# A change to a kernel

A Trainium2 kernel in raw Bass. Each change is traced through the code before it is run; then its result is given, and at the end why.

## The inputs

From the reference program:

~~~python
D_MODEL = 2048
BATCH = 1
SEQ = 512
DEPTH = 1
DEC_BATCH = 8
DEC_SEQ = 8
PAST_LEN = 4096
PAGE_SIZE = 128
N_META = 16
MIX_W = D_MODEL
RET_HEADS = 4
RET_DK = (MIX_W // 2) // RET_HEADS
RET_DV = (MIX_W // 2) // RET_HEADS
RET_CHUNK = 128
RET_THETA = 10000.0
SWA_HD = 64
SWA_HEADS = (MIX_W // 2) // SWA_HD
SWA_KV_HEADS = 2
SWA_GROUP = SWA_HEADS // SWA_KV_HEADS
WINDOW = 128
BUF_LEN = min(WINDOW, PAST_LEN)
ROPE_THETA = 500000.0
ROT_DIM = SWA_HD // 4
FFN_HIDDEN = -(-8 * D_MODEL // (3 * 256)) * 256
ALPHA = (2.0 * DEPTH) ** 0.25
BETA = (8.0 * DEPTH) ** -0.25
LN_EPS = 1e-5
NEG_INF = -1e30
PROJ_SIZES = (RET_HEADS * RET_DK, RET_HEADS * RET_DK, RET_HEADS * RET_DV, RET_HEADS * RET_DV,
              SWA_HEADS * SWA_HD, SWA_KV_HEADS * SWA_HD, SWA_KV_HEADS * SWA_HD)
PROJ_W = sum(PROJ_SIZES)
kernel_name = "hymba_retention_swa_sink_deepnorm_step"
_drawn_inputs = setup_inputs
def setup_inputs(seed: int = 0) -> dict:
    key = jax.random.key(seed)
    ks = jax.random.split(key, 20)
    f32 = jnp.float32
    nrm = lambda k, shape, s: jax.random.normal(k, shape, f32) * s
    return {
        "x_prompt": nrm(ks[0], (BATCH, SEQ, D_MODEL), 1.0),
        "x_sample": nrm(ks[1], (DEC_BATCH, DEC_SEQ, D_MODEL), 1.0),
        "state_ret": nrm(ks[2], (DEPTH, DEC_BATCH, RET_HEADS, RET_DK, RET_DV), 0.5),
        "cache_swa_k": nrm(ks[3], (DEPTH, DEC_BATCH, BUF_LEN, SWA_KV_HEADS, SWA_HD), 1.0),
        "cache_swa_v": nrm(ks[4], (DEPTH, DEC_BATCH, BUF_LEN, SWA_KV_HEADS, SWA_HD), 1.0),
        "meta_tokens": nrm(ks[5], (N_META, D_MODEL), 1.0),
        "ln_emb_g": 1.0 + nrm(ks[6], (D_MODEL,), 0.02),
        "ln_emb_b": nrm(ks[7], (D_MODEL,), 0.02),
        "w_in": nrm(ks[8], (DEPTH, D_MODEL, PROJ_W), D_MODEL ** -0.5),
        "w_out": nrm(ks[9], (DEPTH, MIX_W, D_MODEL), BETA * MIX_W ** -0.5),
        "swa_sinks": nrm(ks[10], (DEPTH, SWA_HEADS), 0.5),
        "ln_mix_g": 1.0 + nrm(ks[11], (DEPTH, D_MODEL), 0.02),
        "ln_mix_b": nrm(ks[12], (DEPTH, D_MODEL), 0.02),
        "w_ffn_gate": nrm(ks[13], (DEPTH, D_MODEL, FFN_HIDDEN), D_MODEL ** -0.5),
        "w_ffn_up": nrm(ks[14], (DEPTH, D_MODEL, FFN_HIDDEN), D_MODEL ** -0.5),
        "w_ffn_down": nrm(ks[15], (DEPTH, FFN_HIDDEN, D_MODEL), BETA * FFN_HIDDEN ** -0.5),
        "ln_ffn_g": 1.0 + nrm(ks[16], (DEPTH, D_MODEL), 0.02),
        "ln_ffn_b": nrm(ks[17], (DEPTH, D_MODEL), 0.02),
    }
def setup_inputs(seed=0):
    import zlib
    import numpy as np
    out = dict(_drawn_inputs(seed))
    spreads = {}
    factors = {'swa_sinks': 8.0,
     'ln_mix_g': 2.794,
     'ln_mix_b': 2.792,
     'ln_ffn_g': 2.906,
     'ln_ffn_b': 2.826}
    for name, (base, spread) in spreads.items():
        noise = np.random.default_rng([zlib.crc32(name.encode()), seed]).standard_normal(out[name].shape)
        drawn = base * np.exp(spread * noise) if base else spread * noise
        out[name] = __import__('jax').numpy.asarray(drawn.astype(out[name].dtype))
    for name, factor in factors.items():
        out[name] = (out[name] * factor).astype(out[name].dtype)
    return out
~~~

## The kernel

This version passes the check below. Parts that the changes do not touch are left out, as marked.

~~~python
from contextlib import ExitStack, contextmanager
import numpy as np
import concourse.bass as bass
from concourse import mybir
F32 = mybir.dt.float32
F32R = mybir.dt.float32r
ALU = mybir.AluOpType
ACT = mybir.ActivationFunctionType
AX_X = mybir.AxisListType.X
P = 128
D = 2048
SEQ, N_META = 512, 16
DEC_B, DEC_T = 8, 8
PAST = 4096
HEADS, DK = 4, 256
HD, WINDOW, ROT = 64, 128, 16
FFN = 5632
LN_EPS = 1e-5
ALPHA = 2.0 ** 0.25
TP = N_META + SEQ
TS = DEC_B * DEC_T
T = TP + TS
NT = T // 2
M0 = N_META
TL = T - M0
NL = TL // 2
KT = D // P
KP = 4
# ... lines 29 to 34 left out
CHUNKS = [(0, N_META)] + [(N_META + 128 * c, 128) for c in range(4)] + [(TP, TS)]
# ... lines 36 to 43 left out
PER_HEAD = 2 + 3 * NO
SAMPLE_STEPS = 12
GB = DEC_B // 2
# ... lines 47 to 52 stand in the diff
DOWN_LOOPS = 4
POOL_ROWS = 6
CACHE_SLOTS = 3
def shape_constants():
# ... lines 57 to 61 left out
    half = ROT // 2
# ... lines 63 to 97 left out
    neg = f(-1e30)
# ... lines 99 to 115 left out
        self.eng, self.sem, self.base, self.n = eng, sem, 0, 0
    def link(self, ins, met=None):
# ... lines 118 to 131 left out
def hymba_step_kernel(nc, I, O):
    with ExitStack() as ctx:
        RB = KT * T * 4
        R0, R1, R2, R3, R4 = (n * RB for n in range(5))
# ... lines 136 to 138 left out
        def at(name, shape, off, dt=F32):
            return nc.alloc_sbuf_tensor_at(name, shape, dt, offset=base + off)
# ... lines 141 to 150 left out
        yb = at("yb", [P, KT, T], R1)[:, :, M0:T]
# ... lines 152 to 159 left out
        small = keep("small", [P, 160])
# ... lines 161 to 215 left out
        ptn = sp("ptn", [TS, 2, P])
        os_ = sp("os_", [P, 8, TS])
        osm = sp("osm", [P, 8, TS])
# ... lines 219 to 228 stand in the diff
        mean = ta("mean", [P, TL])
        T_OFF = ta.off
        ones = ta("ones", [P, P])
        shift = ta("shift", [P, TL])
        acc_s = ta("acc_s", [P, TL])
        acc_q = ta("acc_q", [P, TL])
        msq = at("msq", [P, TL], R0)
        cg = at("cg", [P, 2, TL], R5)
        cu = at("cu", [P, 2, TL], R5 + 2 * TL * 4)
# ... lines 238 to 240 left out
        W_OFF = (END - UNIT) // 32 * 32
        unit_raw = [at("unit_raw0", [P, 2, HK, 2 * P], W_OFF),
                    at("unit_raw1", [P, 2, HK, 2 * P], 4 * OPB)]
        SLOTS_AT = (R2 + 10 * OPB, R1 + RB // 2, R1 + RB // 2 + 2 * SLOT)
        uh = [at(f"uh{i}", [P, HK, P], o, F32R) for i, o in enumerate(SLOTS_AT)]
        ul = [at(f"ul{i}", [P, HK, P], o + SLOT, F32R) for i, o in enumerate(SLOTS_AT)]
        assert 4 * OPB + UNIT <= R1 + RB // 2 and R1 + RB // 2 + 4 * SLOT <= R2
        assert R2 + 10 * OPB + 2 * SLOT <= R4 + 3 * SLOTS * PIECE and T_OFF + 2 * SLOT + 512 <= W_OFF
        DRING = KP * P * SLOTS * 4
        raw_d = at("raw_d", [P, SLOTS, KP, P], W_OFF)
# ... lines 251 to 262 stand in the diff
        h_dram = nc.dram_tensor("h_dram", (D, TL), F32).ap()
        f_dram = nc.dram_tensor("f_dram", (FFN, TL), F32).ap()
        G = ctx.enter_context(nc.psum_tensor("G", [P, 2, 2, 512], F32))
        A = ctx.enter_context(nc.psum_tensor("A", [P, 4, 512], F32))
        def gt(par):
            return G[:, par, :, 0:NT]
        def gl(par):
            return G[:, par, :, 0:NL]
        def halves(ap):
            return ap.rearrange("p (h t) -> p h t", h=2)
        def f32(ap):
            return ap.bitcast(F32)
        def sem(name):
            return ctx.enter_context(nc.semaphore(name))
# ... lines 277 to 280 left out
        g_free = [sem(f"g_free{i}") for i in range(2)]
# ... lines 282 to 285 left out
        piece_used = sem("piece_used")
# ... lines 287 to 371 left out
        var_ready = sem("var_ready")
        dev_ready = sem("dev_ready")
        centred = sem("centred")
# ... lines 375 to 380 stand in the diff
        unit_in = [sem(f"unit_in{i}") for i in range(2)]
        w_sum = sem("w_sum")
        unit_hi = sem("unit_hi")
        unit_lo = sem("unit_lo")
        product_done = sem("product_done")
# ... lines 386 to 389 left out
        f_out = sem("f_out")
# ... lines 391 to 402 left out
        B_SWA = RET_BLOCKS * HEADS
        B_OUT = B_SWA + 10
        B_FFN = B_OUT + KT
        DN = KT // KP
        B_LAST = B_FFN + (GROUPS - 1) * DN
        U_IN = KT // 2
        U_OUT = U_IN + B_OUT // 2
# ... lines 410 to 417 stand in the diff
        TT = [(128 * i, 128) for i in range(4)] + [(SEQ, TS)]
        def ret_cols(h):
            return [V_COL + h * DK, V_COL + 128 + h * DK, K_COL + h * DK, K_COL + 128 + h * DK,
# ... lines 421 to 425 left out
        def wait_apart(eng, s, count, met=vec_ready, n=1):
            if isinstance(count, int):
                eng.wait_ge(s, count)
                return
            count = eng.to_reg(count)
# ... lines 431 to 439 stand in the diff
            def pieces(b, src, col):
                for q in range(SLOTS):
                    wait_apart(sp_, piece_lo, b * 4 + (q + 1), piece_lo, 4)
                    sp_.dma_start(raw[:, q], src[q * 512:(q + 1) * 512, bass.ds(col, P)].rearrange(
                        "(k p) n -> p k n", p=P)).then_inc(raw_in[q], 16)
            def out_pieces(b, i, half):
                for q in range(SLOTS):
                    wait_apart(sp_, piece_lo, b * 4 + (q + 1), piece_lo, 4)
# ... lines 448 to 450 left out
            def down(b, g, rb):
                for q in range(SLOTS):
                    sp_.wait_ge(piece_lo, b * 4 + (q + 1))
                    sp_.dma_start(raw_d[:, q], w_down[bass.ds(g * 512, 512), bass.ds(rb * 512 + q * P, P)].rearrange(
                        "(k p) n -> p k n", p=P)).then_inc(raw_in[q], 16)
# ... lines 456 to 462 stand in the diff
                for z, col in enumerate(ret_cols(h)):
                    pieces(h * RET_BLOCKS + z, w_in, col)
            pieces(B_SWA, w_in, SK_COL)
            pieces(B_SWA + 1, w_in, SV_COL)
            with sp_.Fori(0, 8) as j:
                pieces(j + (B_SWA + 2), w_in, j * P + SQ_COL)
# ... lines 469 to 486 stand in the diff
            with sp_.Fori(1, GROUPS) as g:
                with sp_.Fori(0, DN) as rb_:
                    down(g * DN + (rb_ + B_FFN), g, rb_)
            for tt, (t0, n) in enumerate(TT):
                sp_.wait_ge(y_done, tt + 1)
                dst = O["y_s"].rearrange("b t d -> (b t) d") if tt == 4 else O["y_p"][0, t0:t0 + n, :]
                sp_.dma_start(dst, yo[0:n, tt, :]).then_inc(y_out, 16)
            sp_.wait_ge(y_out, 16 * len(TT))
        @block.tensor
        def _(pe):
            def piece(b, q, par, use, hi, lo, first=False, ks=(0, KP), t0=0):
                nt = NT if t0 == 0 else NL
                if ks[0] == 0:
                    pe.wait_ge(piece_lo, b * 4 + (q + 5))
                    if q == 0 and not first:
                        pe.wait_ge(g_free[par], use)
                if first:
                    pe.wait_ge(x_lo, KP * q + ks[1])
                for k in range(*ks):
                    kk = KP * q + k
                    for w, x, one in ((wh, hi, kk == 0), (wh, lo, False), (wl, hi, False)):
                        for n in range(2):
                            mm = pe.matmul(G[:, par, n, 0:nt], w[:, q, k, :], x[:, kk, t0 + n * nt:t0 + (n + 1) * nt],
# ... lines 510 to 512 left out
            def down(b, gs, use, qs_=range(SLOTS)):
                for q in qs_:
                    pe.wait_ge(piece_lo, b * 4 + (q + 5))
                    pe.wait_ge(g_free[q % 2], use + q // 2)
                    for n in range(2):
                        for k in range(KP):
                            for w, x, one in ((wh_d, fh, k == 0), (wh_d, fl, False), (wl_d, fh, False)):
                                mm = pe.matmul(G[:, q % 2, n, 0:NL], w[:, q, k, :], x[gs][:, k, n * NL:(n + 1) * NL],
                                               start=one, stop=(k == KP - 1 and w is wl_d))
                    mm.then_inc(piece_used, 1)
            def out_piece(b, q, use, half, ks=(0, KP)):
# ... lines 524 to 527 left out
                for k in range(*ks):
                    kk = half * (KT // 2) + q % 2 * KP + k
                    for w, x, one in ((wh, mh, q % 2 == 0 and k == 0), (wh, ml, False), (wl, mh, False)):
                        for n in range(2):
                            mm = pe.matmul(G[:, q // 2, n, 0:NL], w[:, q, k, :], x[:, kk, M0 + n * NL:M0 + (n + 1) * NL],
# ... lines 533 to 539 left out
            for k in range(KT):
                if k >= 2:
                    pe.wait_ge(g_free[k % 2], k // 2)
                for c, n in enumerate(IN_TILES):
                    if k == 0:
                        pe.wait_ge(in_normed, c + 1)
                    bank, col = (k % 2 * 2 + c // 3, c % 3 * 128)
# ... lines 547 to 770 left out
            def cache_logits(b):
# ... lines 772 to 776 left out
                for kv in range(2):
# ... lines 778 to 780 left out
                    mm = pe.matmul(A[r, 1, P:P + TS], q_b, k2[r, kv, TP:T], start=True, stop=True)
# ... lines 782 to 788 left out
            def cache_weigh(b):
                pe.wait_ge(c_kept, b + 1)
                for kv in range(2):
# ... lines 792 to 795 left out
                    mm = pe.matmul(o, v_tok[0:TS, 5, r], ptn[:, b % 2, r], start=False, stop=(b == DEC_B - 1),
# ... lines 797 to 813 left out
            def column_sums(x, bank=0):
                for n in range(2):
                    mm = pe.matmul(A[:, bank + n, 0:NL], ones[:, :], x[:, n * NL:(n + 1) * NL], start=True, stop=True)
                return mm
            pe.wait_ge(osm_lo, 1)
            for q in range(SLOTS):
                out_piece(B_OUT + KT // 2, q, U_OUT2, 1)
                if q == 0:
                    pe.wait_ge(ones_ready, 3)
                    column_sums(yb[:, 0, :]).then_inc(shift_part, 1)
            with pe.Fori(1, KT // 2) as i:
                for q in range(SLOTS):
                    out_piece(i + (B_OUT + KT // 2), q, i + U_OUT2, 1)
            pe.wait_ge(shift_ready, 1)
            pe.wait_ge(sum_done, KT + 1)
# ... lines 829 to 839 stand in the diff
                elif j == 4:
                    pe.wait_ge(part_kept, u * 3 + 2)
                elif j == 6:
                    pe.wait_ge(block_done, u * 4 + 1)
                bank = (G[:, 0, 0, 0:NL], G[:, 0, 1, 0:NL], G[:, 1, 0, 0:NL], G[:, 1, 1, 0:NL]) if par == 0 else \
                    tuple(A[:, i, 0:NL] for i in range(4))
                out = bank[(0, 1, 0, 2, 0, 3, 1)[j]]
                one = j in (0, 1, 3, 5)
                xh_, xl_ = ops_hl[j]
                for k in range(HK):
                    for n, (w, x) in enumerate(((uh, xh_), (uh, xl_), (ul, xh_))):
# ... lines 851 to 864 stand in the diff
                    down(g * DN + (r + B_FFN), gs, (g * DN + r) * 2 + U_FFN)
            pe.wait_ge(block_done, 4 * (UNITS - 1))
            pe.wait_ge(f_lo, KP)
            for r in range(DN):
                down(B_FFN + r, 0, U_FFN + 2 * r)
            with pe.Fori(0, DOWN_LOOPS) as i:
                downs(i * 2 + 1, 1)
                downs(i * 2 + 2, 0)
            pe.wait_ge(f_lo, KP * (GROUPS - 1))
            with pe.Fori(0, DN) as r:
                down(r + (B_LAST - DN), 1, r * 2 + (U_LAST - 2 * DN))
            pe.wait_ge(f_lo, KP * GROUPS)
            pe.wait_ge(block_done, 4 * UNITS)
            def turn_out(rb_, tts=range(len(TT))):
                for par in range(2):
                    pe.wait_ge(g_free[par], U_LAST + 2 * rb_ + 2)
# ... lines 881 to 895 left out
        def _(act):
# ... lines 897 to 909 left out
            for i, n in enumerate(IN_TILES):
# ... lines 911 to 913 left out
                act.activation(xin[0:n, i, :], xin[0:n, i, :], ACT.Identity, bias=small[0:n, in_col(4, i)],
                               scale=small[0:n, in_col(3, i)]).then_inc(in_normed, 1)
# ... lines 916 to 1101 left out
            act.copy(mh[:, 8:16, TP:T], osm[:, :, :]).then_inc(osm_hi, 1)
            def square(r, par, done):
                act.wait_ge(g_free[par], done)
                if not isinstance(r, int) or r >= 2:
                    act.wait_ge(squares_done, r - 1)
                act.activation(ln_t[:, par, :], yb[:, r, :] if isinstance(r, int) else
                               yb[:, bass.ds(r, 1), :].rearrange("p o t -> p (o t)"), ACT.Square).then_inc(squared, 1)
# ... lines 1109 to 1112 left out
            with act.Fori(1, KT // 2 - 1) as i:
                hi(i + (b + 1), 0)
                square(i * 2 - 1, 1, i + U_OUT2)
                hi(i + (b + 1), 1)
# ... lines 1117 to 1125 stand in the diff
            act.activation(rstd[:, :], rstd[:, :], ACT.Sqrt).then_inc(dev_ready, 1)
            k1, k2_ = slice(0, HK), slice(HK, KT)
            t_a, t_b = slice(0, NL), slice(NL, TL)
            def operand_hi(j, src, neg=False):
                if neg:
                    act.activation(ops_hl[j][0][:, :, :], src, ACT.Identity, scale=-1.0).then_inc(op_hi, 1)
                else:
                    act.copy(ops_hl[j][0][:, :, :], src).then_inc(op_hi, 1)
            def weight_hi(u, par, j, slot, sets=None):
                raw_ = unit_raw[par]
                if j == 0:
                    act.wait_ge(unit_in[par], sets)
                if j in (1, 2, 3, 4):
                    act.wait_ge(w_sum, u * 4 + (0, 2, 3, 4, 4)[j])
                src = (raw_[:, 0, :, 0:P], raw_[:, 0, :, P:2 * P], t2[:, :, :], t2[:, :, :], t1[:, :, :],
                       raw_[:, 1, :, 0:P], raw_[:, 1, :, P:2 * P])[j]
                act.copy(uh[slot][:, :, :], src).then_inc(unit_hi, 1)
            def keep_part(par, part):
                bank = G[:, 0, 0, 0:NL] if par == 0 else A[:, 0, 0:NL]
# ... lines 1145 to 1163 stand in the diff
                    weight_hi(u, par, j, slots[j], m * 32 + 32)
# ... lines 1165 to 1207 stand in the diff
                act.copy(fh[gs][:, k, :], f_raw[gs][:, k, :]).then_inc(f_hi, 1)
            def hi_d(b, q):
                hi(b, q, to=wh_d, of=raw_d)
            act.wait_ge(product_done, S_LAST + 2)
            for k in range(KP):
                f_split(0, 0, k)
            act.wait_ge(product_done, UNITS * PROD - 2)
            keep_part(1, 2)
            act.wait_ge(unit_lo, S_LAST)
            for q in range(SLOTS):
                hi_d(B_FFN, q)
            def downs(b0, f_count, gs, q_free):
                with act.Fori(0, DN) as r:
                    act.wait_ge(f_in[gs], f_count)
                    act.wait_ge(piece_used, q_free)
# ... lines 1223 to 1249 left out
        def _(dve):
# ... lines 1251 to 1264 left out
            for i, n in enumerate(IN_TILES):
                dve.wait_ge(x_in[i], 32 if i == 4 else 16)
                for k in range(4):
                    ins = dve.bn_stats(small[0:n, 6 * k:6 * k + 6], xin[0:n, i, 512 * k:512 * (k + 1)])
# ... lines 1269 to 1512 left out
            def complete(b, q, r):
# ... lines 1514 to 1516 left out
                dve.tensor_tensor(y, y, gl(q // 2), ALU.add).then_inc(g_free[q // 2], 1)
# ... lines 1518 to 1520 left out
            dve.tensor_scalar(halves(shift[:, :]), A[:, 0:2, 0:NL], float(KT), None, ALU.mult).then_inc(shift_ready, 1)
# ... lines 1522 to 1526 left out
            with dve.Fori(1, KT // 2 - 1) as i:
                for q in range(SLOTS):
                    lo(i + (b + 1), q)
                    if q % 2:
# ... lines 1531 to 1536 stand in the diff
            dve.wait_ge(var_part, 1)
            dve.scalar_tensor_tensor(out=halves(rstd[:, :]), in0=A[:, 2:4, 0:NL], scalar=LN_EPS, in1=halves(msq[:, :]),
                                     op0=ALU.add, op1=ALU.subtract).then_inc(var_ready, 1)
            dve.wait_ge(dev_ready, 1)
            c.link(dve.reciprocal(rstd[:, :], rstd[:, :]))
# ... lines 1542 to 1555 stand in the diff
            def weight_sum(u, par, n, sets=None):
                raw_ = unit_raw[par]
                a11, a21, a12, a22 = raw_[:, 0, :, 0:P], raw_[:, 0, :, P:], raw_[:, 1, :, 0:P], raw_[:, 1, :, P:]
                if n == 0:
                    dve.wait_ge(unit_in[par], sets)
                    if not isinstance(u, int) or u > 0:
                        dve.wait_ge(unit_lo, u * PROD - 2)
                elif n == 2:
                    dve.wait_ge(w_sum, u * 4 + 1)
                elif n == 3:
                    dve.wait_ge(w_sum, u * 4 + 3)
                    dve.wait_ge(unit_lo, u * PROD + 3)
                out, x, y = ((t1[:, :, :], a21, a22), (a21, a11, a21), (t2[:, :, :], t1[:, :, :], a11),
                             (t2[:, :, :], t2[:, :, :], a12))[n]
                dve.tensor_tensor(out, x, y, ALU.add).then_inc(w_sum, 1)
            def weight_lo(u, par, j, slot):
                raw_ = unit_raw[par]
                src = (raw_[:, 0, :, 0:P], raw_[:, 0, :, P:2 * P], t2[:, :, :], t2[:, :, :], t1[:, :, :],
                       raw_[:, 1, :, 0:P], raw_[:, 1, :, P:2 * P])[j]
                dve.wait_ge(unit_hi, u * PROD + (j + 1))
                dve.tensor_tensor(ul[slot][:, :, :], src, f32(uh[slot][:, :, :]), ALU.subtract).then_inc(unit_lo, 1)
            def block(u, par, n):
                bank = (G[:, 0, 1, 0:NL], G[:, 1, 0, 0:NL], G[:, 1, 1, 0:NL]) if par == 0 else \
                    tuple(A[:, i, 0:NL] for i in (1, 2, 3))
                c_ = (cg, cu)[par]
                c11, c12, c21, c22 = c_[:, 0, t_a], c_[:, 0, t_b], c_[:, 1, t_a], c_[:, 1, t_b]
                if n == 0:
# ... lines 1583 to 1592 stand in the diff
                ins.then_inc(block_done, 1)
            def f_make(u, m):
# ... lines 1595 to 1602 stand in the diff
                    elif j == 5 and next_sets is not None:
                        weight_sum(u + 1, 1 - par, 0, next_sets)
                        weight_sum(u + 1, 1 - par, 1)
# ... lines 1606 to 1612 stand in the diff
                    dve.wait_ge(centred, r + 1)
                    dve.tensor_tensor(ln_t[:, r % 2, :], yb[:, r, :], rstd[:, :], ALU.mult).then_inc(normed, 1)
# ... lines 1615 to 1649 stand in the diff
                def at_step(j):
                    for n in ((0, 1), (2,), (3,), (), (), (), ())[j]:
                        block(u, 1, n)
# ... lines 1653 to 1667 stand in the diff
            lap(LAPS - 1, last=True)
            def lo_d(b, q):
                lo(b, q, to=wl_d, of=raw_d, high=wh_d)
# ... lines 1671 to 1677 stand in the diff
            lo_d(B_FFN, 1)
            last(2)
            lo_d(B_FFN, 2)
            lo_d(B_FFN, 3)
            def f_rest(gs, r, count):
                dve.wait_ge(f_hi, count)
                dve.tensor_tensor(fl[gs][:, bass.ds(r, 1), :], f_raw[gs][:, bass.ds(r, 1), :],
                                  f32(fh[gs][:, bass.ds(r, 1), :]), ALU.subtract).then_inc(f_lo, 1)
            def add(b, q, r):
                dve.wait_ge(piece_used, b * 4 + (q + 1))
# ... lines 1688 to 1709 left out
            def out_stats(rb_, tts=range(len(TT))):
                for tt in tts:
                    n = TT[tt][1]
                    dve.wait_ge(y_kept, rb_ * 5 + tt + 1)
                    ins = dve.bn_stats(ostats[0:n, tt, 6 * rb_:6 * rb_ + 6], yo[0:n, tt, rb_ * 512:(rb_ + 1) * 512])
# ... lines 1715 to 1737 left out
        def _(pool):
# ... lines 1739 to 1865 left out
            def sums(i, par, r, ahead):
# ... lines 1867 to 1873 left out
                pool.tensor_tensor(acc_q[:, :], acc_q[:, :], ln_t[:, par, :], ALU.add).then_inc(squares_done, 1)
# ... lines 1875 to 1883 left out
                sums(KT // 2 - 1, par, KT - 2 + par, False)
            pool.wait_ge(squares_done, KT)
# ... lines 1886 to 1902 stand in the diff
            f_load(0, 0)
            f_load(1, 1)
            for half in range(2):
                pool.wait_ge(h_kept[half], 16 * HK)
# ... lines 1907 to 1913 stand in the diff
            pool.wait_ge(f_out, 16 * PAIRS)
            for g in range(2, GROUPS):
                pool.wait_ge(f_lo, KP * (g - 1))
                f_load(g, g % 2)
            pool.wait_ge(piece_used, 4 * B_LAST)
            for row, name in ((g_row, "ln_ffn_g"), (b_row, "ln_ffn_b")):
                pool.dma_start(row[:, :], I[name].to_broadcast([P, D])).then_inc(gain_in, 16)
# ... lines 1921 to 1928 left out
def kernel(**inputs):
# ... lines 1930 to 1934 left out
    ins = {n: nc.dram_tensor(f"in_{n}", a.shape, F32, kind="ExternalInput").ap() for n, a in arrays.items()}
# ... lines 1936 to 1939 left out
~~~

## The check

Each version is built for the chip and then run in the instruction-level simulator with its race detector on. The run must end, and the outputs must be finite and agree with the reference within bounds. A version can fail by a data race, a semaphore race, a deadlock, NaN or inf, wrong values, a read of memory that it has not written, or a refusal by the build. The simulator fills memory that was never written with NaN and refuses most reads of bytes that still belong to an earlier tile.

## Change 1, to the kernel above

~~~diff
--- before.py
+++ after.py
@@ -47,6 +47,10 @@
 IN_PIECES = (10, 14)
 HK = KT // 2
 PAIRS = HT // 2
+PLAIN = 2
+BLOCKED = PAIRS - PLAIN
+PEEL = 2
+PIECES = HK
 LAP = 3
 PROD = 7
 RING = 3
@@ -219,10 +223,19 @@
         OPB = HK * NL * 4
         UNIT = KT * 2 * P * 4
         SLOT = HK * P * 4
-        def operand(j):
-            off = j * 2 * OPB if j < 2 else R2 + (j - 2) * 2 * OPB
-            return tuple(at(f"{n}{j}", [P, HK, NL], off + i * OPB, F32R) for i, n in enumerate(("oph", "opl")))
-        ops_hl = [operand(j) for j in range(PROD)]
+        PLACE = (2, 1, 0, 5, 6, 4, 3)
+        def place(i):
+            return i * 2 * OPB if i < 2 else R2 + (i - 2) * 2 * OPB
+        ops_hl = [tuple(at(f"{n}{j}", [P, HK, NL], place(PLACE[j]) + i * OPB, F32R) for i, n in enumerate(("oph", "opl")))
+                  for j in range(PROD)]
+        plain_h = [at(f"plain_h{i}", [P, 2, 2 * HK * NL], place(2 + 2 * i), F32R) for i in range(2)]
+        plain_l = [at(f"plain_l{i}", [P, 2, 2 * HK * NL], place(2 + 2 * i) + OPB, F32R) for i in range(2)]
+        for j, i, t in ((0, 0, 0), (5, 1, 0), (3, 1, 1)):
+            ops_hl[j] = tuple(x[i][:, t, 0:HK * NL].rearrange("p (k n) -> p k n", k=HK) for x in (plain_h, plain_l))
+        praw = at("praw", [P, 4, 2, 2, 2 * P], place(1))
+        PLAIN_AT = (R2 + 10 * OPB, place(6), place(6) + 2 * SLOT)
+        pw_h = [at(f"pw_h{i}", [P, 2, 2, 2 * P], o, F32R) for i, o in enumerate(PLAIN_AT)]
+        pw_l = [at(f"pw_l{i}", [P, 2, 2, 2 * P], o + SLOT, F32R) for i, o in enumerate(PLAIN_AT)]
         ta = Area(R5, END)
         ln_t = ta("ln_t", [P, 2, TL])
         rstd = ta("rstd", [P, TL])
@@ -251,12 +264,11 @@
         wh_d = at("wh_d", [P, SLOTS, KP, P], W_OFF + DRING, F32R)
         wl_d = at("wl_d", [P, SLOTS, KP, P], T_OFF, F32R)
         def flat(name, j, i, dt=F32):
-            off = j * 2 * OPB if j < 2 else R2 + (j - 2) * 2 * OPB
-            return at(name, [P, KP, TL], off + i * OPB, dt)
-        f_raw = [flat("f_raw0", 0, 0), flat("f_raw1", 0, 1)]
+            return at(name, [P, KP, TL], place(j) + i * OPB, dt)
+        f_raw = [flat("f_raw0", 2, 0), flat("f_raw1", 2, 1)]
         fh = [flat("fh0", 1, 0, F32R), flat("fh1", 3, 0, F32R)]
         fl = [flat("fl0", 1, 1, F32R), flat("fl1", 3, 1, F32R)]
-        h_rows = [flat("h_rows0", 2, 0), flat("h_rows1", 2, 1)]
+        h_rows = [flat("h_rows0", 0, 0), flat("h_rows1", 0, 1)]
         YO = R2 + 4 * OPB
         yo = at("yo", [P, 5, D], YO)
         g_row, b_row = at("g_row", [P, D], YO + 5 * D * 4), at("b_row", [P, D], YO + 6 * D * 4)
@@ -375,6 +387,15 @@
         normed = sem("normed")
         h_row = sem("h_row")
         h_kept = [sem(f"h_kept{i}") for i in range(2)]
+        row_hi = sem("row_hi")
+        row_lo = sem("row_lo")
+        plain_in = [sem(f"plain_in{i}") for i in range(4)]
+        plain_hi = sem("plain_hi")
+        plain_lo = sem("plain_lo")
+        plain_used = sem("plain_used")
+        plain_done = sem("plain_done")
+        gate_plain = sem("gate_plain")
+        up_plain = sem("up_plain")
         op_sum = sem("op_sum")
         op_hi = sem("op_hi")
         op_lo = sem("op_lo")
@@ -410,8 +431,8 @@
         U_OUT2 = U_OUT + KT // 2
         U_FFN = U_OUT2 + KT // 2
         U_LAST = U_FFN + (GROUPS - 1) * 2 * DN
-        UNITS = 2 * PAIRS
-        LAPS = (PAIRS - 1) // LAP
+        UNITS = 2 * BLOCKED
+        LAPS = (BLOCKED - PEEL) // LAP
         S_LAST = (UNITS - 1) * PROD
         w_in, w_out = I["w_in"][0], I["w_out"][0]
         w_gate, w_up, w_down = I["w_ffn_gate"][0], I["w_ffn_up"][0], I["w_ffn_down"][0]
@@ -431,9 +452,18 @@
             eng.wait_ge(met, n)
             eng.wait_ge(s, count)
         def lap_unit(i, n, par):
-            return i * (2 * LAP) + (2 * (n + 1) + par)
-        def ring_slot(q):
-            return 0 if q < 6 else q % RING
+            return i * (2 * LAP) + (2 * (n + PEEL) + par)
+        def ring_slot(u, j):
+            return (u * PROD + j + 1) % RING
+        def lap_slots(n, par):
+            return [ring_slot(2 * (n + PEEL) + par, j) for j in range(PROD)]
+        def plain_over(eng, q):
+            if q % PIECES == PIECES - 1:
+                eng.wait_ge(plain_done, (q // PIECES + 1) * 8)
+            else:
+                eng.wait_ge(plain_used, q // PIECES * (PIECES - 1) + q % PIECES + 1)
+        def tb_bank(par, i):
+            return G[:, i // 2, i % 2, 0:NL] if par == 0 else A[:, i, 0:NL]
         block = ctx.enter_context(nc.Block())
         @block.sync
         def _(sp_):
@@ -456,7 +486,7 @@
             def unit(m, par):
                 src = (w_gate, w_up)[par]
                 for kh in range(2):
-                    sp_.dma_start(unit_raw[par][:, kh], src[kh * (D // 2):(kh + 1) * (D // 2), bass.ds(m * (2 * P), 2 * P)]
+                    sp_.dma_start(unit_raw[par][:, kh], src[kh * (D // 2):(kh + 1) * (D // 2), bass.ds((m + PLAIN) * (2 * P), 2 * P)]
                                   .rearrange("(k p) n -> p k n", p=P)).then_inc(unit_in[par], 16)
             sp_.wait_ge(x_in[1], 16)
             with sp_.Fori(0, HEADS) as h:
@@ -469,18 +499,36 @@
             for half in range(2):
                 with sp_.Fori(0, KT // 2) as i:
                     out_pieces(i + (B_OUT + half * (KT // 2)), i, half)
-            sp_.wait_ge(piece_used, B_FFN * 4)
-            unit(0, 0)
-            for r in range(KT):
+            def plain_piece(q):
+                c, p = q // PIECES, q % PIECES
+                for par in range(2):
+                    sp_.dma_start(praw[:, q % 4, par], (w_gate, w_up)[par][p * 256:(p + 1) * 256, c * 256:(c + 1) * 256]
+                                  .rearrange("(k p) n -> p k n", p=P)).then_inc(plain_in[q % 4], 16)
+            def h_store(r):
                 sp_.wait_ge(h_row, r + 1)
                 sp_.dma_start(h_dram[r * P:(r + 1) * P, :], yb[:, r, :]).then_inc(h_kept[r // HK], 16)
-            sp_.wait_ge(op_lo, 5)
+            sp_.wait_ge(piece_used, B_OUT * 4)
+            for q in range(4):
+                plain_piece(q)
+            for r in range(KT):
+                h_store(r)
+                if r % 2:
+                    sp_.wait_ge(plain_lo, r // 2 + 1)
+                    plain_piece(r // 2 + 4)
+            unit(0, 0)
+            for q in range(12, 16):
+                sp_.wait_ge(plain_lo, q - 3)
+                plain_piece(q)
+            sp_.wait_ge(op_lo, 4)
             unit(0, 1)
+            for u in (2, 3):
+                sp_.wait_ge(unit_lo, u * PROD - PROD)
+                unit(1, u % 2)
             with sp_.Fori(0, LAPS) as i:
                 for n in range(LAP):
                     for par in range(2):
                         sp_.wait_ge(unit_lo, lap_unit(i, n, par) * PROD - PROD)
-                        unit(i * LAP + (n + 1), par)
+                        unit(i * LAP + (n + PEEL), par)
             sp_.wait_ge(unit_lo, S_LAST)
             for rb_ in range(DN):
                 down(B_FFN + rb_, 0, rb_)
@@ -829,11 +877,39 @@
             column_sums(acc_s).then_inc(mean_part, 1)
             pe.wait_ge(squares_done, KT)
             column_sums(acc_q, 2).then_inc(var_part, 1)
-            def product(u, par, j, slot, first=False):
+            def plain_pair(c):
+                for r in range(KT):
+                    if r % 2 == 0:
+                        pe.wait_ge(plain_lo, c * PIECES + r // 2 + 1)
+                    if c == 0:
+                        pe.wait_ge(row_lo, r + 1)
+                    s = (c * PIECES + r // 2) % RING
+                    for par in range(2):
+                        for i in range(4):
+                            if r == 0 and c == 0:
+                                if par:
+                                    pe.wait_ge(var_ready, 1)
+                                else:
+                                    pe.wait_ge(g_free[i // 2], U_FFN)
+                            elif r == 0:
+                                pe.wait_ge((gate_plain, up_plain)[par], (c - 1) * 4 + i + 1)
+                            for n, (w, x) in enumerate(((pw_h, plain_h), (pw_h, plain_l), (pw_l, plain_h))):
+                                mm = pe.matmul(tb_bank(par, i), w[s][:, par, r % 2, i // 2 * P:(i // 2 + 1) * P],
+                                               x[r // HK][:, i % 2, r % HK * NL:(r % HK + 1) * NL],
+                                               start=(r == 0 and n == 0), stop=(r == KT - 1 and n == 2))
+                            if r == KT - 1:
+                                mm.then_inc(plain_done, 1)
+                    if r % 2 and r < KT - 1:
+                        mm.then_inc(plain_used, 1)
+            for c_ in range(PLAIN):
+                plain_pair(c_)
+            def product(u, par, j, slot):
                 pe.wait_ge(unit_lo, u * PROD + (j + 1))
-                if first:
-                    pe.wait_ge(op_lo, (1, 4, 4, 4, 5, 6, 7)[j])
-                if j == 0 and not first:
+                if u == 0 and j in (1, 4):
+                    pe.wait_ge(op_lo, (0, 3, 0, 0, 4)[j])
+                if u < 2 and j in (0, 1, 3, 5):
+                    pe.wait_ge((gate_plain, up_plain)[u], (PLAIN - 1) * 4 + (1, 2, 0, 3, 0, 4)[j])
+                if j == 0 and u >= 2:
                     pe.wait_ge(block_done, u * 4 - 4)
                 elif j == 2:
                     pe.wait_ge(part_kept, u * 3 + 1)
@@ -851,14 +927,9 @@
                         mm = pe.matmul(out, w[slot][:, k, :], x[:, k, :], start=(one and k == 0 and n == 0),
                                        stop=(k == HK - 1 and n == 2), skip_group_check=True)
                 mm.then_inc(product_done, 1)
-            for par in range(2):
+            for u in range(UNITS):
                 for j in range(PROD):
-                    product(par, par, j, ring_slot(par * PROD + j), first=(par == 0))
-            with pe.Fori(0, LAPS) as i:
-                for n in range(LAP):
-                    for par in range(2):
-                        for j in range(PROD):
-                            product(lap_unit(i, n, par), par, j, ((2 * (n + 1) + par) * PROD + j) % RING)
+                    product(u, u % 2, j, ring_slot(u, j))
             def downs(g, gs):
                 wait_apart(pe, f_lo, g * KP + KP)
                 with pe.Fori(0, DN) as r:
@@ -1117,9 +1188,18 @@
                 hi(i + (b + 1), 2)
                 square(i * 2, 0, i + (U_OUT2 + 1))
                 hi(i + (b + 1), 3)
+            def plain_round(q):
+                act.wait_ge(plain_in[q % 4], q // 4 * 32 + 32)
+                if q >= RING:
+                    plain_over(act, q - RING)
+                act.copy(pw_h[q % RING][:, :, :, :], praw[:, q % 4]).then_inc(plain_hi, 1)
             square(KT - 3, 1, U_FFN - 1)
+            act.activation(small[:, 159:160], small[:, 158:159], ACT.Sqrt)
             square(KT - 2, 0, U_FFN)
             square(KT - 1, 1, U_FFN)
+            act.wait_ge(piece_used, B_FFN * 4)
+            plain_round(0)
+            plain_round(1)
             act.wait_ge(mean_ready, 1)
             act.activation(msq[:, :], mean[:, :], ACT.Square).then_inc(mean_squared, 1)
             act.wait_ge(var_ready, 1)
@@ -1145,19 +1225,21 @@
                 c_ = (cg, cu)[par]
                 dst = (c_[:, 0, t_a], c_[:, 1, t_a], c_[:, 0, t_b])[part]
                 act.copy(dst, bank).then_inc(part_kept, 1)
-            def unit(u, par, m, slots, last_par, before=None):
-                for j in range(PROD):
-                    if before is None:
+            def unit(u, par, m, slots, last_par, js=range(PROD)):
+                for j in js:
+                    if isinstance(u, int) and u == 0 and j == 2:
+                        act.wait_ge(plain_done, PLAIN * 8)
+                    elif not isinstance(u, int) or u * PROD + j > 2:
                         act.wait_ge(product_done, u * PROD + (j - 2))
-                    else:
-                        before(j)
                     if j == 0 and last_par is not None:
                         keep_part(last_par, 2)
                     elif j == 3:
-                        if par == 0:
+                        if isinstance(u, int) and u == 0:
+                            act.wait_ge(up_plain, PLAIN * 4)
+                        elif par == 0:
                             act.wait_ge(f_ready, m)
                         else:
-                            act.wait_ge(f_out, m * 16)
+                            act.wait_ge(f_out, (m + PLAIN) * 16)
                         keep_part(par, 0)
                     elif j == 5:
                         keep_part(par, 1)
@@ -1165,43 +1247,48 @@
                     if j == 3 and par == 1:
                         act.wait_ge(block_done, u * 4)
                         act.activation(cg[:, :, :], cg[:, :, :], ACT.Silu).then_inc(gate_act, 1)
+            def gate_evict(c):
+                for i in range(4):
+                    act.wait_ge(plain_done, c * 8 + i + 1)
+                    if c:
+                        act.wait_ge(up_plain, c * 4)
+                    act.activation(halves(cg[:, i // 2, :])[:, i % 2, :], tb_bank(0, i), ACT.Silu, scale=-1.0).then_inc(gate_plain, 1)
+            plain_round(2)
+            act.activation(small[:, 159:160], small[:, 158:159], ACT.Silu)
             for r in range(KT):
                 act.wait_ge(normed, r + 1)
                 act.activation(yb[:, r, :], ln_t[:, r % 2, :], ACT.Identity,
                                bias=vec[:, 3, r:r + 1], scale=vec[:, 2, r:r + 1]).then_inc(h_row, 1)
-                if r == HK:
-                    act.wait_ge(h_row, HK)
-                    operand_hi(0, yb[:, k1, t_a], neg=True)
-            act.wait_ge(h_row, KT)
-            weight_hi(0, 0, 0, 0, 32)
-            operand_hi(3, yb[:, k2_, t_b])
+                act.wait_ge(h_row, r + 1)
+                act.activation(plain_h[r // HK][:, :, r % HK * NL:(r % HK + 1) * NL], halves(yb[:, r, :]), ACT.Identity,
+                               scale=-1.0).then_inc(row_hi, 1)
+                if r >= 3 and r % 2:
+                    plain_round(r // 2 + 2)
+            gate_evict(0)
+            plain_round(10)
             act.wait_ge(op_sum, 2)
             operand_hi(2, yb[:, k2_, t_b])
-            act.wait_ge(op_sum, 3)
+            for q in (11, 12, 13):
+                plain_round(q)
+            act.wait_ge(op_sum, 4)
+            plain_over(act, 11)
+            operand_hi(6, yb[:, k2_, t_a])
+            plain_round(14)
+            plain_round(15)
+            act.wait_ge(plain_lo, PLAIN * PIECES)
             operand_hi(1, yb[:, k1, t_a])
-            act.wait_ge(product_done, 1)
-            weight_hi(0, 0, 1, 0)
+            act.wait_ge(op_lo, 2)
+            unit(0, 0, 0, [ring_slot(0, j) for j in range(PROD)], None, (0, 1))
+            plain_over(act, 14)
             operand_hi(4, yb[:, k1, t_b])
-            keep_part(0, 0)
-            act.wait_ge(product_done, 2)
-            weight_hi(0, 0, 2, 0)
-            operand_hi(5, yb[:, k2_, t_a])
-            act.wait_ge(product_done, 3)
-            keep_part(0, 1)
-            weight_hi(0, 0, 3, 0)
-            act.wait_ge(op_sum, 4)
-            operand_hi(6, yb[:, k2_, t_a])
-            for j in (4, 5, 6):
-                act.wait_ge(product_done, j)
-                weight_hi(0, 0, j, 0)
-            act.wait_ge(op_lo, 7)
-            unit(1, 1, 0, [ring_slot(PROD + j) for j in range(PROD)], 0)
+            gate_evict(1)
+            unit(0, 0, 0, [ring_slot(0, j) for j in range(PROD)], None, range(2, PROD))
+            for u in range(1, 2 * PEEL):
+                unit(u, u % 2, u // 2, [ring_slot(u, j) for j in range(PROD)], 1 - u % 2)
             with act.Fori(0, LAPS) as i:
                 for n in range(LAP):
                     for par in range(2):
-                        v = 2 * (n + 1) + par
-                        unit(lap_unit(i, n, par), par, i * LAP + (n + 1), [(v * PROD + j) % RING for j in range(PROD)],
-                             1 - par)
+                        unit(lap_unit(i, n, par), par, i * LAP + (n + PEEL), lap_slots(n, par), 1 - par)
             def f_split(g, gs, k):
                 if k == 0:
                     act.wait_ge(f_in[gs], g // 2 * 16 + 16 if isinstance(g, int) else g)
@@ -1531,6 +1618,11 @@
                         complete(i + b, q, i * 2 + q // 2)
             complete(B_FFN - 1, 1, KT - 2)
             complete(B_FFN - 1, 3, KT - 1)
+            def plain_rest(q):
+                dve.wait_ge(plain_hi, q + 1)
+                dve.tensor_tensor(pw_l[q % RING][:, :, :, :], praw[:, q % 4], f32(pw_h[q % RING][:, :, :, :]), ALU.subtract)\
+                    .then_inc(plain_lo, 1)
+            plain_rest(0)
             dve.wait_ge(mean_part, 1)
             dve.tensor_copy(halves(mean[:, :]), A[:, 0:2, 0:NL]).then_inc(mean_ready, 1)
             dve.wait_ge(mean_squared, 1)
@@ -1542,14 +1634,10 @@
             k1, k2_ = slice(0, HK), slice(HK, KT)
             t_a, t_b = slice(0, NL), slice(NL, TL)
             b11, b12, b21, b22 = yb[:, k1, t_a], yb[:, k1, t_b], yb[:, k2_, t_a], yb[:, k2_, t_b]
-            def operand_lo(j, src, count, neg=False):
+            def operand_lo(j, src, count):
                 dve.wait_ge(op_hi, count)
                 h_, l_ = ops_hl[j]
-                if neg:
-                    dve.scalar_tensor_tensor(out=l_[:, :, :], in0=src, scalar=-1.0, in1=f32(h_[:, :, :]), op0=ALU.mult,
-                                             op1=ALU.subtract).then_inc(op_lo, 1)
-                else:
-                    dve.tensor_tensor(l_[:, :, :], src, f32(h_[:, :, :]), ALU.subtract).then_inc(op_lo, 1)
+                dve.tensor_tensor(l_[:, :, :], src, f32(h_[:, :, :]), ALU.subtract).then_inc(op_lo, 1)
             def operand_sum(out, a, b, count):
                 dve.tensor_tensor(out, a, b, ALU.subtract).then_inc(op_sum, 1)
                 dve.wait_ge(op_sum, count)
@@ -1583,10 +1671,10 @@
                     dve.wait_ge(part_kept, u * 3 + 3)
                     ins = dve.tensor_tensor(c22, c12, bank[0], ALU.add)
                 elif n == 1:
-                    ins = dve.scalar_tensor_tensor(out=c12, in0=c12, scalar=-1.0, in1=bank[1], op0=ALU.mult, op1=ALU.add)
+                    ins = dve.scalar_tensor_tensor(out=c12, in0=c12, scalar=-1.0, in1=bank[1], op0=ALU.mult, op1=ALU.subtract)
                 elif n == 2:
                     dve.wait_ge(product_done, u * PROD + 6)
-                    ins = dve.scalar_tensor_tensor(out=c11, in0=c11, scalar=-1.0, in1=bank[2], op0=ALU.mult, op1=ALU.add)
+                    ins = dve.scalar_tensor_tensor(out=c11, in0=c11, scalar=-1.0, in1=bank[2], op0=ALU.mult, op1=ALU.subtract)
                 else:
                     dve.wait_ge(product_done, u * PROD + 7)
                     ins = dve.tensor_tensor(c21, c21, bank[0], ALU.add)
@@ -1595,8 +1683,8 @@
                 dve.wait_ge(gate_act, m + 1)
                 dve.wait_ge(block_done, u * 4 + 4)
                 dve.tensor_tensor(cu[:, :, :], cg[:, :, :], cu[:, :, :], ALU.mult).then_inc(f_ready, 1)
-            def unit(u, par, slots, before, next_sets):
-                for j in range(PROD):
+            def unit(u, par, slots, before, next_sets, js=range(PROD)):
+                for j in js:
                     weight_lo(u, par, j, slots[j])
                     if j == 2:
                         weight_sum(u, par, 3)
@@ -1606,7 +1694,7 @@
                     elif j == 6 and next_sets is not None:
                         weight_sum(u + 1, 1 - par, 2)
                     before(j)
-            for r in range(KT):
+            def normalize(r):
                 if r >= 2:
                     dve.wait_ge(h_row, r - 1)
                 if r < POOL_ROWS:
@@ -1615,35 +1703,52 @@
                 else:
                     c.link(dve.tensor_tensor(ln_t[:, r % 2, :], yb[:, r, :], mean[:, :], ALU.subtract))
                     dve.tensor_tensor(ln_t[:, r % 2, :], ln_t[:, r % 2, :], rstd[:, :], ALU.mult).then_inc(normed, 1)
-                if r == 11:
-                    operand_lo(0, b11, 1, neg=True)
-            weight_lo(0, 0, 0, 0)
-            dve.wait_ge(h_kept[0], 16 * HK)
-            dve.wait_ge(h_row, KT)
+            def up_evict(c):
+                for i in range(4):
+                    dve.wait_ge(plain_done, c * 8 + 4 + i + 1)
+                    dve.wait_ge(gate_plain, c * 4 + i + 1)
+                    if c:
+                        dve.wait_ge(f_out, c * 16)
+                    dve.scalar_tensor_tensor(out=halves(cu[:, i // 2, :])[:, i % 2, :], in0=tb_bank(1, i), scalar=-1.0,
+                                             in1=halves(cg[:, i // 2, :])[:, i % 2, :], op0=ALU.mult, op1=ALU.mult)\
+                        .then_inc(up_plain, 1)
+            normalize(0)
+            for r in range(KT):
+                if r + 1 < KT:
+                    normalize(r + 1)
+                if r % 2 == 0:
+                    plain_rest(r // 2 + 1)
+                dve.wait_ge(row_hi, r + 1)
+                k = r % HK
+                dve.scalar_tensor_tensor(out=plain_l[r // HK][:, :, k * NL:(k + 1) * NL], in0=halves(yb[:, r, :]), scalar=-1.0,
+                                         in1=f32(plain_h[r // HK][:, :, k * NL:(k + 1) * NL]), op0=ALU.mult, op1=ALU.subtract)\
+                    .then_inc(row_lo, 1)
+            plain_rest(9)
+            for half in range(2):
+                dve.wait_ge(h_kept[half], 16 * HK)
+            dve.wait_ge(row_lo, KT)
             operand_sum(b12, b12, b11, 1)
-            operand_lo(3, b22, 2)
-            dve.wait_ge(h_kept[1], 16 * HK)
+            dve.wait_ge(normed, KT)
+            up_evict(0)
+            plain_rest(10)
             operand_sum(b22, b22, b12, 2)
-            operand_lo(2, b22, 3)
             operand_sum(b11, b11, b22, 3)
-            operand_lo(1, b11, 4)
+            plain_rest(11)
+            operand_sum(b21, b21, b22, 4)
+            operand_lo(2, b22, 1)
+            plain_rest(12)
             weight_sum(0, 0, 0, 32)
             weight_sum(0, 0, 1)
-            weight_lo(0, 0, 1, 0)
+            plain_rest(13)
             weight_sum(0, 0, 2)
-            weight_lo(0, 0, 2, 0)
-            operand_lo(4, b12, 5)
-            weight_sum(0, 0, 3)
-            weight_lo(0, 0, 3, 0)
-            operand_lo(5, b21, 6)
-            operand_sum(b21, b21, b22, 4)
-            weight_lo(0, 0, 4, 0)
-            operand_lo(6, b21, 7)
-            weight_lo(0, 0, 5, 0)
-            weight_sum(1, 1, 0, 32)
-            weight_sum(1, 1, 1)
-            weight_lo(0, 0, 6, 0)
-            weight_sum(1, 1, 2)
+            operand_lo(6, b21, 2)
+            plain_rest(14)
+            plain_rest(15)
+            operand_lo(1, b11, 3)
+            unit(0, 0, [ring_slot(0, j) for j in range(PROD)], lambda j: None, 32, (0, 1))
+            operand_lo(4, b12, 4)
+            up_evict(1)
+            unit(0, 0, [ring_slot(0, j) for j in range(PROD)], lambda j: None, 32, range(2, PROD))
             def after_gate(u):
                 return lambda j: [block(u, 0, n) for n in ((0, 1), (2,), (3,), (), (), (), ())[j]]
             def after_up(u, m):
@@ -1653,15 +1758,15 @@
                     if j == 2:
                         f_make(u, m)
                 return at_step
-            unit(1, 1, [ring_slot(PROD + j) for j in range(PROD)], after_gate(0), 2 * 32)
+            for u in range(1, 2 * PEEL):
+                unit(u, u % 2, [ring_slot(u, j) for j in range(PROD)],
+                     after_gate(u - 1) if u % 2 else after_up(u - 1, u // 2 - 1), (u + 1) // 2 * 32 + 32)
             def lap(i, last=False):
                 for n in range(LAP):
-                    m = i * LAP + (n + 1)
+                    m = i * LAP + (n + PEEL)
                     for par in range(2):
-                        v = 2 * (n + 1) + par
                         u = lap_unit(i, n, par)
-                        unit(u, par, [(v * PROD + j) % RING for j in range(PROD)],
-                             after_gate(u - 1) if par else after_up(u - 1, m - 1),
+                        unit(u, par, lap_slots(n, par), after_gate(u - 1) if par else after_up(u - 1, m - 1),
                              None if last and n == LAP - 1 and par else m * 32 + (32 + 32 * par))
             with dve.Fori(0, LAPS - 1) as i:
                 lap(i)
@@ -1671,7 +1776,7 @@
             for k in range(KP):
                 dve.wait_ge(f_hi, k + 1)
                 dve.tensor_tensor(fl[0][:, k, :], f_raw[0][:, k, :], f32(fh[0][:, k, :]), ALU.subtract).then_inc(f_lo, 1)
-            last = after_up(UNITS - 1, PAIRS - 1)
+            last = after_up(UNITS - 1, BLOCKED - 1)
             last(0)
             lo_d(B_FFN, 0)
             last(1)
@@ -1886,17 +1991,22 @@
             pool.wait_ge(mean_ready, 1)
             for r in range(POOL_ROWS):
                 pool.tensor_tensor(yb[:, r, :], yb[:, r, :], mean[:, :], ALU.subtract).then_inc(centred, 1)
+            def f_save(m):
+                pool.dma_start(f_dram[bass.ds(m * (2 * P), 2 * P), :].rearrange("(n p) t -> p n t", p=P), cu[:, :, :])\
+                    .then_inc(f_out, 16)
             def f_store(m):
                 pool.wait_ge(f_ready, m + 1)
-                pool.dma_start(f_dram[bass.ds(m * (2 * P), 2 * P), :].rearrange("(n p) t -> p n t", p=P), cu[:, :, :])\
-                    .then_inc(f_out, 16)
+                f_save(m + PLAIN)
             def f_load(g, gs):
                 pool.dma_start(f_raw[gs][:, :, :], f_dram[bass.ds(g * 512, 512), :].rearrange("(k p) t -> p k t", p=P))\
                     .then_inc(f_in[gs], 16)
             def h_load(r):
                 pool.dma_start(h_rows[r % 2][:, :, :], h_dram[r * 512:(r + 1) * 512, :].rearrange("(k p) t -> p k t", p=P))\
                     .then_inc(h_in[r % 2], 16)
-            with pool.Fori(0, PAIRS - 1) as m:
+            for m in range(PLAIN):
+                pool.wait_ge(up_plain, m * 4 + 4)
+                f_save(m)
+            with pool.Fori(0, BLOCKED - 1) as m:
                 f_store(m)
             pool.wait_ge(product_done, S_LAST + 1)
             pool.wait_ge(f_out, 16 * (PAIRS - 1))
@@ -1907,7 +2017,7 @@
             pool.wait_ge(product_done, S_LAST + 3)
             h_load(0)
             h_load(1)
-            f_store(PAIRS - 1)
+            f_store(BLOCKED - 1)
             for r in range(2, DN):
                 pool.wait_ge(g_free[1], U_FFN + 2 * (r - 2) + 2)
                 h_load(r)
~~~

### Trace

**1. Diff in order.**
- Constants: `PLAIN=2`, `BLOCKED=20`, `PEEL=2`, `PIECES=8`, since `PAIRS=22`.
- Layout: `PLACE` permutes the operands; new `plain_h/l`, `praw`, `pw_h/l`; `f_raw` and `h_rows` swap places.
- Nine new semaphores. `UNITS=40`, `LAPS=18/3=6`. Ring slot is `(u*PROD+j+1)%3`.
- sync: plain pieces are loaded between the h stores; units 2 and 3 are peeled.
- tensor: `plain_pair` on banks G and A; products unrolled.
- scalar: `plain_round`, `gate_evict`, two dummy activations on `small[:,158:160]`.
- vector: `plain_rest`, `up_evict`, new operand order, two subtracts in `block`.
- gpsimd: `f_save` for the plain pairs, then the shifted stores.

**2. Bytes.** `OPB=8*288*4=9216`, `RB=37888`, `SLOT=4096`.
- `place(1)=18432`; `praw` holds 4·2·2·256·4=16384 B and ends at 34816, below R1.
- `plain_h[0]` puts half 0 at place 2 and half 1 at place 3; `plain_l` is one OPB further. Only the first 2304 elements of each 4608-element row are used, so high and low interleave exactly. `plain_h[1]` takes places 4 and 5.
- Slots 1 and 2 of `pw` run from R2+73728 to R2+90112; slot 0 starts at R2+92160. No overlap.

**3. Does an early `praw` load hit live data?** It waits for `piece_used` B_OUT*4, but the queue has already issued the last `out_pieces`. Those wait on `piece_lo` near the end of half 1, behind `osm_lo`. The declarations of `xh` and `mh` are left out, so what lived in R0 is not decided here.

**4. `pw` first writes.** The slots cover the old raw/wh/wl ring and the bytes just below it. `act.wait_ge(piece_used, B_FFN * 4)` precedes `plain_round(0)`, so the tensor reads have ended.

**5. Piece pipeline.**
- Piece 4 goes out at r=1 after `plain_lo` 1, piece 11 at r=15 after 8, piece 12 after 9: always q-3, so the reused `praw` slot is free.
- `plain_round(3)` at r=3 needs `plain_used` 1, which needs `row_lo` 2 and `plain_lo` 1; vector gives both before it asks for `plain_hi` 4 at r=4.
- Middle: `plain_rest(8)` at r=14 needs the round made at r=13, which needs `plain_over(5)`: used 6, rows to 11. Present.
- `plain_round(10)` needs `plain_over(7)`, that is `plain_done` 8. Present after pair 0.
- `plain_round(15)` needs used 12, reached with `plain_lo` 13. No cycle.

**6. PSUM.** Pair 0 waits `g_free` U_FFN for G and `var_ready` for A. Pair 1 waits `gate_plain` or `up_plain` i+1 per bank. Each 288-column group owns one 2 KiB bank, so the first matmul's bit clearing, which the Trainium skill's PSUM page puts at a whole bank, hurts no other group.

**7. Evictions.** `cg` lies on `ln_t`, `cu` on `rstd` and `mean`. Pair 0's `plain_done` follows `row_lo` 16, and the scalar queue waited `h_row` 16. `up_evict(0)` follows `dve.wait_ge(normed, KT)`. Pair 1 waits `up_plain` 4 before touching `cg`, and `f_out` 16 before `cu`. Silu of -1 times a negated product gives the gate; up times -1 is right too.

**8. Operand sums against readers of `yb`.** They follow both `h_kept` counts of 128, and `row_hi` 16 inside the loop. `op_hi` order is 2, 6, 1, 4, matching `operand_lo` counts 1 to 4.

**9. Overwrites.**
- Operand 6 takes place 3, plain rows 0–7. `plain_over(act, 11)` is used 11 = 7+4, that is pair 1 rows to 7. Exactly the last read.
- Operand 1 takes `praw`, after `plain_lo` 16.
- Operand 4 takes `pw` slots 1 and 2. `plain_over(act, 14)` means pieces to 14 are used; piece 15 is in slot 0.
- `uh` slots 1 and 2 cover `yb` rows 8–15; `act.wait_ge(op_lo, 2)` ends operands 2 and 6, the last readers there.
- `uh` slot 0 at j=2 waits `plain_done` 16.
- `unit(0,1)` loads over low `yb` rows after `op_lo` 4.

**10. Signs.** Products 3 and 5 now use -b22 and -b21, so banks 2 and 3 flip. Formerly `-c12 + bank`; now `op1=ALU.subtract` gives `-c12 - bank`, likewise for c11. Operand 0 was already negative. Values agree.

**11. Blocked units.**
- Unit 0 waits gate_plain 5, 6, 7, 8 at j=0, 1, 3, 5, on banks 0 to 3; unit 1 does so with `up_plain`. `op_lo` 3 at j=1 covers operands 1 and 2; 4 at j=4 covers 4 and 6.
- Slot reuse: product n-3 done is `product_done` n-2, as waited.
- Loads: unit 2 waits for 64, unit 4 for 96. The last lap has i=5, n=2: m=19, u=39.
- `f_out` before `cu` reuse is (m+2)*16. Before `f_load(0, 0)` 2+19=21 stores equal `PAIRS-1`.

**12. Tail.** `f_raw` sits on operand 0 after S_LAST+1; `fh0` on operand 1 after +2; `h_rows` on operand 2 after +3. `fh1` is at place 3, now operand 6, read until S_LAST+7, where it used to be operand 3. The visible scalar wait is only `UNITS * PROD - 2`. The later `act.wait_ge(piece_used, q_free)` would close this if `q_free` exceeds B_FFN*4, because the first `down` follows every product. The call values are left out, so this stays a risk.

**13. Dummy activations.** They read `small[:,158:159]` on all partitions. The printed lines show no writer; the writes of `small` are mostly left out. Column 159 is only a sink.

**14. Weighing.** Every printed chain closes, with exact counts at the tight overwrites. Two places rest on unseen lines: `fh1` (race) and column 158 (unwritten read). The riskiest new access that is closed is operand 6 over place 3, closed by `plain_over(act, 11)`. The forecast is a pass.

Verdict before the run: it passes the check (chance of passing: 72 in 100).

### Result

The version passed the check. It also gave the right result on a Trainium2 chip.

## Why change 1 passed

A near version read memory that it had not written, or went out of bounds:

~~~text
RuntimeError: Attempt to read data for sbuf tensor oph0_110 (id: 68) accessed memory that's potentially conflicting with
  - plain_h0_124 (line 144, 
~~~

From that version to this one:

~~~diff
--- before.py
+++ after.py
@@ -231,4 +231,6 @@
         plain_h = [at(f"plain_h{i}", [P, 2, 2 * HK * NL], place(2 + 2 * i), F32R) for i in range(2)]
         plain_l = [at(f"plain_l{i}", [P, 2, 2 * HK * NL], place(2 + 2 * i) + OPB, F32R) for i in range(2)]
+        for j, i, t in ((0, 0, 0), (5, 1, 0), (3, 1, 1)):
+            ops_hl[j] = tuple(x[i][:, t, 0:HK * NL].rearrange("p (k n) -> p k n", k=HK) for x in (plain_h, plain_l))
         praw = at("praw", [P, 4, 2, 2, 2 * P], place(1))
         PLAIN_AT = (R2 + 10 * OPB, place(6), place(6) + 2 * SLOT)
~~~

Products 0, 3 and 5 no longer have an `operand_hi`/`operand_lo` of their own. Their inputs, the negated b11, b22 and b21, are what the row loops wrote into `plain_h` and `plain_l`.

The loop `for j, i, t in ((0, 0, 0), (5, 1, 0), (3, 1, 1))` makes these operands views of those tensors. Element row t is 4608·4 = 18432 B, which is 2·`OPB`. So t=0 of `plain_h[0]` is `place(2)`, and t=0 and t=1 of `plain_h[1]` are `place(4)` and `place(5)`: the places that `PLACE` gives operands 0, 5 and 3. Pair 0 already waited for `row_lo` 16 on the tensor queue, so the data is complete before product 0.

The near version lacks only that loop. There `oph0` stays a separate tensor at the same address, never written under its own name. The message fits this: a read of `oph0_110` is reported as potentially conflicting with `plain_h0_124`. Operands 3 and 5 would likely be refused too; the run stopped before them.

The message and the repair point to the deciding rule: in the simulator, most reads of bytes must go through the tensor that wrote them. The addresses coincide, so the refusal is the checker's; no chip run of the near version is shown.

The trace in hindsight. No single step decided it. Steps 2, 5, 9 and 11 closed the space, the piece pipeline, the overwrites and the counts, and they recount correctly but for one. The rebinding of operands 0, 3 and 5 was never tested for tensor names: step 10 speaks only of signs ("Operand 0 was already negative"), without asking who writes these operands under which name.

Step 9 is false in "`uh` slots 1 and 2 cover `yb` rows 8–15": 18944+16384 = 35328 B, at 2368 B per row, ends inside row 14. It does no harm. Step 1 is also off in "Nine new semaphores": there are nine names, but `plain_in` is a list of four, so twelve semaphores. Step 14 counts "Two places" on unseen lines, although step 3 had left R0 undecided as well.

Steps 3, 4, 12 and 13 rested on left-out lines. In the simulator the pass settles `fh1` and column 158: no race and no unwritten read was reported. The chip run showed only a right result.

To carry over. When a change drops the writes of an operand because another tensor at the same address already holds the data, check that every later read goes through a view of the tensor that wrote it, and that the view's strides land on the intended blocks.
